# A change to a kernel

A Trainium2 kernel in Tile. Each change is traced through the code before it is run; then its result is given, and at the end why.

## The inputs

From the reference program:

~~~python
D_MODEL = 1024
BATCH = 1
SEQ = 256
DEPTH = 2
MEM_LEN = 256
HEAD_DIM = 64
LRU_WIDTH = 256
LRU_BLOCKS = 4
LRU_BLOCK = LRU_WIDTH // LRU_BLOCKS
CONV_WIDTH = 4
LRU_C = 8.0
FOX_HEADS = 8
FOX_WIDTH = FOX_HEADS * HEAD_DIM
RET_HEADS = 4
RET_WIDTH = RET_HEADS * HEAD_DIM
MIX_WIDTH = LRU_WIDTH + FOX_WIDTH + RET_WIDTH
SPLIT_SIZES = (LRU_WIDTH, LRU_WIDTH, FOX_WIDTH, FOX_WIDTH, FOX_WIDTH, FOX_HEADS, RET_WIDTH, RET_WIDTH, RET_WIDTH, RET_WIDTH)
IN_WIDTH = sum(SPLIT_SIZES)
CROSS_HEADS = 4
CROSS_HEAD_DIM = D_MODEL // CROSS_HEADS
D_FF = ((8 * D_MODEL + 3 * 256 - 1) // (3 * 256)) * 256
Q_BLOCK = 128
RET_CHUNK = 128
ROPE_THETA = 10000.0
EPS = 1e-6
kernel_name = 'hymba_style_lru_fox_retention_hybrid'
~~~

The reference program's inputs, by name, type and shape:

~~~text
x: float32 [1, 256, 1024]
mem: float32 [1, 256, 1024]
positions: int32 [1, 256]
pre_mix_g: float32 [2, 1024]
post_mix_g: float32 [2, 1024]
w_in: float32 [2, 1024, 3080]
conv_w: float32 [2, 4, 256]
conv_b: float32 [2, 256]
w_rg: float32 [2, 4, 64, 64]
b_rg: float32 [2, 256]
w_ig: float32 [2, 4, 64, 64]
b_ig: float32 [2, 256]
lru_lambda: float32 [2, 256]
fox_b_f: float32 [2, 8]
w_out: float32 [2, 1024, 1024]
pre_cross_g: float32 [2, 1024]
post_cross_g: float32 [2, 1024]
mem_norm_g: float32 [1024]
w_cq: float32 [2, 1024, 1024]
w_ck: float32 [2, 1024, 1024]
w_cv: float32 [2, 1024, 1024]
w_co: float32 [2, 1024, 1024]
pre_ffn_g: float32 [2, 1024]
post_ffn_g: float32 [2, 1024]
w_gate: float32 [2, 1024, 2816]
w_up: float32 [2, 1024, 2816]
w_down: float32 [2, 2816, 1024]
~~~

## The kernel

This version passes the check below. Parts that the changes do not touch are left out, as marked.

~~~python
import heapq
from contextlib import ExitStack
import ml_dtypes
import numpy as np
import concourse.bass as bass
import concourse.tile as tile
from concourse import mybir
from concourse._compat import with_exitstack
F32 = mybir.dt.float32
F32R = mybir.dt.float32r
BF16 = mybir.dt.bfloat16
I32 = mybir.dt.int32
AF = mybir.ActivationFunctionType
ALU = mybir.AluOpType
AX = mybir.AxisListType.X
P = 128
D = 1024
KC = D // P
SEQ = 256
NT = SEQ // P
DEPTH = 2
# ... lines 22 to 24 left out
NEG = -1e30
HD = 64
RAW_BUFS = 5
SPLIT_BUFS = 8
WORK_BUFS = 21
# ... lines 30 to 46 stand in the diff
G_MEM, G_CROSS, G_FFN = 16, 24, 40
L_CW, L_CB, L_BR, L_BI, L_LAM = 56, 72, 76, 80, 84
N_ROWS = 88
def _constants():
    i = np.arange(P)
    gamma = 1.0 - np.exp2(-5.0 - np.arange(4, dtype=np.float64))
    diff = np.arange(SEQ)[None, None, :] - i[:, None, None]
# ... lines 54 to 57 left out
    mask = np.concatenate([m, m, m, m, z, m, z, m, np.eye(P)], axis=1)
    f = [np.eye(P), i[:, None] <= i[None, :], np.ones((P, P)), dec.reshape(P, -1), inv]
    return [np.asarray(x, np.float32) for x in f], mask.astype(ml_dtypes.bfloat16)
def _pack(inp):
    (eye, tri, ones, dec, inv), mask = _constants()
    pack = np.zeros((P, C_END), np.float32)
    pack[:, C_ID:C_ID + P] = eye
    pack[:, C_TRI:C_TRI + P] = tri
    pack[:, C_ONE:C_ONE + P] = ones
    pack[:, C_DEC:C_INV] = dec
    pack[:, C_INV:C_BD] = inv
    pack[0:N_FIRST, C_R1:C_R1 + P] = inp["pre_mix_g"].reshape(-1, P)
    for r0, name in ((G_MEM, "mem_norm_g"), (G_CROSS, "pre_cross_g"), (G_FFN, "pre_ffn_g"), (L_CW, "conv_w"),
# ... lines 71 to 77 stand in the diff
        for h in range(2):
            bd[h, :, :, g, :, h, :] = w[:, :, h].transpose(2, 0, 1, 3)
    return pack, mask
def _pieces(total, bits):
    parts, rest = [], total
    for b in bits:
        q = np.floor(rest * 2.0 ** b) / 2.0 ** b
        parts.append(float(q))
        rest -= q
    parts.append(float(rest))
    return parts
def _span(ap):
    lo = ap.offset
    hi = lo + 1 + sum((n - 1) * abs(st) for st, n in list(ap.ap)[1:])
    return ap.tensor.name, lo, hi
def _size(ap):
    return int(np.prod(ap.shape[1:]))
class Flow:
    def __init__(self):
        self.clock = {"PE": 0.0, "ACT": 0.0, "DVE": 0.0, "POOL": 0.0, "DMA": 0.0}
        self.seq, self.tasks, self.pumps, self.written, self.hold = 0, [], [], {}, 0
        self.free = {}
    @property
    def now(self):
        return self.clock["PE"]
    def write(self, ap, t):
        name, lo, hi = _span(ap)
        old = [w for w in self.written.get(name, []) if not (lo <= w[0] and w[1] <= hi)]
        self.written[name] = old + [(lo, hi, t)]
    def ready(self, ap):
        name, lo, hi = _span(ap)
# ... lines 109 to 115 stand in the diff
    def _push(self, gen, wait):
        if isinstance(wait, (int, float)):
            at = self.now + wait
        else:
            at = max(self.ready(x) for x in (wait if isinstance(wait, list) else [wait]))
        self.seq += 1
        heapq.heappush(self.tasks, (at, self.seq, gen))
    def spawn(self, gen, wait=0.0):
        self._push(gen, wait)
        self.run()
    def run(self):
        while self.tasks and self.tasks[0][0] <= self.now:
            _, _, gen = heapq.heappop(self.tasks)
            wait = next(gen, None)
            if wait is not None:
                self._push(gen, wait)
# ... lines 132 to 135 left out
    def need(self, cond):
        while not cond():
            assert self.tasks, "nothing left that could bring this about"
            self.clock["PE"] = max(self.now, self.tasks[0][0])
            self.tick()
TABLES = {AF.Tanh: 0, AF.Exp: 0, AF.Sin: 1, AF.Sqrt: 2}
class Engine:
    def __init__(self, eng, name, flow):
        self.eng, self.name, self.flow, self.table = eng, name, flow, AF.Tanh
    def __getattr__(self, op):
        fn = getattr(self.eng, op)
        def call(*args, **kw):
            aps = [x for x in list(args) + [v for k, v in kw.items() if k not in ("out", "accum_out")]
                   if hasattr(x, "tensor")]
            outs = [kw[k] for k in ("out", "accum_out") if k in kw]
            if "out" not in kw:
                outs.append(aps.pop(0))
# ... lines 153 to 161 stand in the diff
            fn(*args, **kw)
        return call
    def cost(self, op, outs, ins, kw):
        n = max(_size(x) for x in outs + ins[:1])
        if self.name == "ACT":
            f = ([x for x in kw["funcs"] if x in TABLES] or [self.table])[0]
            load, self.table = 1.3 * (TABLES.get(f) != TABLES.get(self.table)), f
            return load + 0.1 + n * 0.833e-3 + 0.09 * ("accum_out" in kw) + 0.09 * (len(ins) > 1)
        if self.name == "POOL":
# ... lines 171 to 174 left out
            return 0.15 + n * (0.9e-3 if kw.get("op1") is not None else 3.4e-3)
        if op == "reciprocal":
            return 0.06 + n * 6.3e-3
        psum = any(x.space == bass.MemoryType.PSUM for x in outs + ins)
        one = op in ("tensor_copy", "tensor_scalar", "memset") and not psum
        return 0.13 + n * (0.52e-3 if one else 1.04e-3)
class Block:
    def __init__(self, src, n, nk, per=None):
        self.src, self.n, self.nk = src.rearrange("(c p) n -> p c n", p=P), n, nk
# ... lines 184 to 186 left out
        self.parts, self.uses = {}, {}
# ... lines 188 to 191 left out
def decoder(ctx: ExitStack, tc: tile.TileContext, a, out):
    nc = tc.nc
    flow = Flow()
    V, S, PO = Engine(nc.vector, "DVE", flow), Engine(nc.scalar, "ACT", flow), Engine(nc.gpsimd, "POOL", flow)
    SY = Engine(nc.sync, "SP", flow)
    cp = ctx.enter_context(tc.tile_pool(name="const", bufs=1))
    wp = ctx.enter_context(tc.tile_pool(name="weights", bufs=1))
    kp = ctx.enter_context(tc.tile_pool(name="work", bufs=1))
# ... lines 200 to 206 left out
    def work(shape, dt=F32, n="w"):
        return kp.tile(shape, dt, tag="w", name=nm(n), bufs=WORK_BUFS)
# ... lines 209 to 212 left out
    def const(shape, dt=F32, n="c"):
        return cp.tile(shape, dt, tag=nm(n), name=nm(n))
    def matmul(out_ap, lhsT, rhs, start, stop):
        nc.tensor.matmul(out_ap, lhsT, rhs, start=start, stop=stop)
        passes = 4 if lhsT.dtype == F32 else 1
        flow.issue("PE", max(_size(out_ap) * passes, 256) / 2400.0 + 0.003, [out_ap], [lhsT, rhs])
# ... lines 219 to 224 left out
    def root(out_ap, x, t, y):
        V.tensor_scalar(t.bitcast(I32), x.bitcast(I32), 1, None, op0=ALU.logical_shift_right)
        V.tensor_scalar(y.bitcast(I32), t.bitcast(I32), -1, 0x5F3759DF, op0=ALU.mult, op1=ALU.add)
        s = 1.0
        for _ in range(3):
            V.tensor_tensor(t, y, y, op=ALU.mult)
            V.tensor_tensor(t, t, x, op=ALU.mult)
            V.scalar_tensor_tensor(y, t, -3.0 * s * s, y, op0=ALU.add, op1=ALU.mult)
            s = -2.0 * s * s * s
        V.scalar_tensor_tensor(out_ap, y, 1.0 / s, x, op0=ALU.mult, op1=ALU.mult)
    def softplus(out_ap, x, n):
        ab, e, d, w, w2, q = (small([P, n], n=k) for k in ("ab", "e", "d", "aw", "aw2", "aq"))
        V.scalar_tensor_tensor(ab, x, -1.0, x, op0=ALU.mult, op1=ALU.max)
        S.activation(e, ab, AF.Exp, bias=0.0, scale=-1.0)
        PO.tensor_scalar(d, e, 2.0, None, op0=ALU.add)
        yield d
        V.reciprocal(d, d)
        PO.tensor_tensor(w, e, d, op=ALU.mult)
        PO.tensor_tensor(w2, w, w, op=ALU.mult)
        PO.tensor_scalar(q, w2, 2.0 / 17.0, 2.0 / 15.0, op0=ALU.mult, op1=ALU.add)
        for k in range(6, -1, -1):
            PO.tensor_tensor(q, q, w2, op=ALU.mult)
            PO.tensor_scalar(q, q, 2.0 / (2 * k + 1), None, op0=ALU.add)
        PO.tensor_tensor(q, q, w, op=ALU.mult)
        PO.tensor_scalar(ab, x, 0.0, None, op0=ALU.max)
        PO.tensor_tensor(out_ap, ab, q, op=ALU.add)
    def pick(out_ap, ins):
        c, r = flow.clock, max(flow.ready(x) for x in ins)
# ... lines 253 to 261 stand in the diff
        matmul(ps_ap, xl, wh, False, last)
    def half(ap, c):
        return ap[:, SEQ * c:SEQ * c + SEQ]
    def halves(ap, n=2):
        return ap.rearrange("p (c i) -> p c i", c=n)
    def transposes(src_list):
        b = bank("tr")
# ... lines 269 to 273 left out
    plan, at = [], {"load": 0, "split": 0, "slots": 0, "use": 0}
    spare = []
    freed = {"raw": [0.0] * RAW_BUFS, "split": [0.0] * SPLIT_BUFS}
    def columns(w, c0, n, per=None):
        b = Block(w[:, c0:c0 + n], n, KC, per)
        plan.extend((b, i) for i in range(KC // b.per))
        return b
    def rowblock(w, r0, ks, side=False):
        bs = []
        for k in ks:
            b = Block(w[r0 + k * P:r0 + (k + 1) * P, :], D, 1)
            b.side = side
# ... lines 286 to 293 stand in the diff
            flow.free[rv.tensor.name] = freed["raw"].pop(0)
# ... lines 295 to 300 stand in the diff
        side = spare and b.side
        if at["slots"] == SPLIT_BUFS and not side:
            return
        c = flow.clock
        idle = max(c["ACT"], flow.ready(b.parts[i]) - 0.5) < c["PE"] + SLACK and c["DVE"] < c["PE"] + 2 * SLACK
        lead = at["split"] - at["use"] - 1
        here = flow.ready(b.parts[i]) < c["PE"] + SLACK
        if force or (idle and not flow.hold) or (here and lead < (LEAD if not flow.hold else HOLD_LEAD)):
            m = b.per * b.n
            if side:
                b.slot = spare.pop()
                hi, lo = (kp.tile([P, D], F32R, tag=f"mt{x}{b.slot}", name=nm(x), bufs=1) for x in "hl")
            else:
# ... lines 314 to 321 stand in the diff
            at["split"] += 1
    def weights(b, k, total, sl=None):
        i = b.piece(k)
        while not isinstance(b.parts.get(i), tuple):
            before = dict(at)
            pump(True)
            assert before != at, "the stream of weights is stuck"
        at["use"] = max(at["use"], b.index[i])
        c = b.uses[i] = b.uses.get(i, 0) + 1
        if c == total * b.per:
            if b.slot is None:
                at["slots"] -= 1
                freed["split"].append(flow.now + 0.6)
            else:
                spare.append(b.slot)
        o = (k % b.per) * b.n
        lo_, hi_ = (0, b.n) if sl is None else (sl.start, sl.stop)
        return tuple(x[:, o + lo_:o + hi_] for x in b.parts[i])
    def project(x, b):
        q = bank("acc")
        for k in range(KC):
            wh, wl = weights(b, k, NT)
            mm3(q[:, 0:b.n], x[0][:, k, :], x[1][:, k, :], wh, wl, k == 0, k == KC - 1)
            flow.tick()
        return q
    def project_t(x, b):
        q = bank("acc")
        for c in range(2):
            for k in range(KC):
                wh, wl = weights(b, k, 2, slice(P * c, P * c + P))
                mm3(halves(half(q, c)), wh, wl, x[0][:, :, k, :], x[1][:, :, k, :], k == 0, k == KC - 1)
                flow.tick()
        return q
    X = [const([P, D], n="x") for _ in range(NT)]
# ... lines 356 to 362 stand in the diff
    identb = maskb[:, 1024:1024 + P]
    minus_half = const([P, 4], n="mh")
# ... lines 365 to 376 stand in the diff
        PO.dma_start(out=posi, in_=a["positions"][0].rearrange("(t p) -> p t", p=P))
        PO.dma_start(out=cst[:, C_DEC:C_END], in_=a["pack"][:, C_DEC:C_END])
        for t in range(NT):
            PO.dma_start(out=msrc[t], in_=a["mem"][0, t * P:(t + 1) * P, :])
        state["loaded"] = True
    def rotary_tables():
        posf = small([P, NT])
        V.tensor_copy(posf, posi)
        ang, n1, n2, s, s2, m = (work([P, NT, 32], n="ang") for _ in range(6))
        inv = cst[:, C_INV:C_BD]
        for t in range(NT):
            PO.tensor_scalar(ang[:, t, :], inv, posf[:, t:t + 1], None, op0=ALU.mult)
# ... lines 389 to 391 left out
        t1, t2, t3, t4, t5, t6 = _pieces(big, (-8, 0, 8, 16, 24))
        d1, d2, d3 = _pieces(two_pi, (8, 19))
        def rint(dst, src, f):
            PO.tensor_scalar(dst, src, f, magic, op0=ALU.mult, op1=ALU.add)
            PO.tensor_scalar(dst, dst, -magic, None, op0=ALU.add)
        def less(dst, src, n, part):
            PO.tensor_scalar(m, n, -part, None, op0=ALU.mult)
# ... lines 399 to 410 stand in the diff
        V.scalar_tensor_tensor(s2, s, -1.0, s, op0=ALU.mult, op1=ALU.max)
# ... lines 412 to 417 stand in the diff
        return g
    def pair(key):
        return tuple(kp.tile([P, NT, KC, P], F32R, tag=key + x, name=nm(key + x), bufs=1) for x in "hl")
    def mixed():
        return [tuple(kp.tile([P, KC, P], F32R, tag=f"mt{x}{t}", name=nm("mt" + x), bufs=1) for x in "hl")
                for t in range(NT)]
    xt_all, mem_all = pair("xt"), pair("mem")
# ... lines 425 to 431 stand in the diff
        xg = work([P, 4, P], n="xg")
        gb = cols[:, g0 + 4 * half:g0 + 4 * half + 4].unsqueeze(2).to_broadcast([P, 4, P])
        V.tensor_tensor(xg, quads(b), gb, op=ALU.mult)
        S.copy(h, xg)
        return l, xg, h
    def rest(l, xg, h):
        V.tensor_tensor(l, xg, h, op=ALU.subtract)
    def start_norm(nrm, pr, t):
        nrm.x = tuple(x[:, t] for x in pr)
        nrm.rs = small([P, 1], n="rstd")
    def scale_norm(nrm, src):
        ss = small([P, 1], n="ss")
        junk = kp.tile([P, D], BF16, tag="junk", name=nm("junk"), bufs=1)
        S.activation(junk, src, AF.Square, bias=0.0, scale=D ** -0.5, accum_out=ss)
        PO.tensor_scalar(ss, ss, EPS, None, op0=ALU.add)
        rsqrt(nrm.rs, ss)
# ... lines 448 to 464 stand in the diff
        for c in range(2):
            junk = kp.tile([P, D], BF16, tag="junk", name=nm("junk"), bufs=1)
            S.activation(junk[:, 0:512], dn[c], AF.Square, bias=0.0, scale=D ** -0.5, accum_out=sq[:, c:c + 1])
        y = [work([P, 512], n="y") for c in range(2)]
        for c, sl in enumerate(cut):
            V.tensor_tensor(y[c], dn[c], g[:, sl], op=ALU.mult)
        V.scalar_tensor_tensor(ss, sq[:, 0:1], eps, sq[:, 1:2], op0=ALU.add, op1=ALU.add)
        rsqrt(rs, ss)
        if not last:
            start_norm(nrm, xt_all, t)
        flow.hold += t in HOLD
        yield POST_WAIT
        for c, sl in enumerate(cut):
            V.scalar_tensor_tensor(X[t][:, sl], y[c], rs, X[t][:, sl], op0=ALU.mult, op1=ALU.add)
            if last:
                SY.dma_start(out=out[0, t * P:(t + 1) * P, sl], in_=X[t][:, sl])
        todo = []
        for c, sl in enumerate(cut if not last else []):
            yield X[t][:, sl]
            todo.append(flip_half(nrm, X[t], g0, c))
        for r in todo:
            rest(*r)
        flow.hold -= t in HOLD
        if last:
            nrm.done = 1
            return
        scale_norm(nrm, X[t])
    def rows_product(lhs, blocks, ks, ready, spawn_post, ahead=2):
        dn = [[None] * 2 for _ in range(NT)]
        def step(t, ki, c):
# ... lines 495 to 497 left out
            flow.need(lambda: ready(t, k))
            sl = slice(512 * c, 512 * c + 512)
            wh, wl = weights(blocks[ki], 0, 2 * NT, sl)
            mm3(dn[t][c], lhs[t][0][:, k, :], lhs[t][1][:, k, :], wh, wl, ki == 0, ki == KC - 1)
# ... lines 502 to 504 left out
                for c in range(2):
                    step(t, ki, c)
        late = range(ahead, KC)
        for t in range(NT):
            for ki, c in ([(ki, c) for c in range(2) for ki in late] if t < NT - 1 else
# ... lines 510 to 516 stand in the diff
        lf, cum, kT, qT = [None] * NT, [None] * NT, [None] * NT, [None] * NT
        rs = [None] * NT
        def use_fv_hi(t, q):
            S.activation(v[t][:, 256:512], q[:, 0:256], AF.Copy, bias=0.0, scale=rs[t])
            z, lf[t], cum[t] = small([P, 8], n="z"), small([P, 8], n="lf"), small([P, 8], n="cum")
            V.scalar_tensor_tensor(z, q[:, 256:264], rs[t], bf[:, l, :], op0=ALU.mult, op1=ALU.add)
            V.tensor_scalar(z, z, -1.0, None, op0=ALU.mult)
            yield from softplus(lf[t], z, 8)
# ... lines 525 to 530 left out
        def use_fv_lo(t, q):
            S.activation(v[t][:, 0:256], q[:, 0:256], AF.Copy, bias=0.0, scale=rs[t])
            got["v", t] = 1
            return
            yield
        def augmented(t, q, scale, c_col, sign, dst):
            aug = work([P, 8, 66], n="aug")
            qv = q.rearrange("p (h d) -> p h d", h=8)
            if scale is None:
# ... lines 540 to 546 stand in the diff
            yield aug
            for g in range(2):
                b = transposes([aug[:, 4 * g + j, :] for j in range(4)])
                r = work([P, 4, P], n="augT")
                S.copy(r[0:66], quads(b[0:66, :]))
                dst.append(r)
        def use_fk(t, q):
            kT[t] = []
            yield from augmented(t, q, None, 64, 1.0, kT[t])
            got["k", t] = 1
        def use_fq(t, q):
            qT[t] = []
            yield from augmented(t, q, HD ** -0.5, 65, -1.0, qT[t])
            while not all((x, s) in got for x in "kv" for s in range(t + 1)):
                yield 0.3
            if t > 0:
                while ("fo", t - 1) not in got:
                    yield 0.3
            yield from fox(t)
        def fox(t):
# ... lines 567 to 570 left out
            state = []
            def logits(g, hs):
# ... lines 573 to 584 left out
                for i in range(nh):
                    S.activation(e[:, i * w1:(i + 1) * w1], b[:, i * w1:(i + 1) * w1], AF.Exp,
                                 bias=mx[:, h0 + i:h0 + i + 1], scale=1.0, accum_out=rsum[:, h0 + i:h0 + i + 1])
# ... lines 588 to 612 left out
            V.reciprocal(ri, rsum)
            o = work([P, 8, HD], n="fo")
# ... lines 615 to 620 left out
            split(mt[t][0][:, 2:6, :], mt[t][1][:, 2:6, :], quads(tb))
            for k in range(2, 6):
                got["mt", t, k] = 1
        lxp, lyT = [None], [None]
        def use_lru(t, q):
            s = work([P, 512], n="lxy")
# ... lines 627 to 633 stand in the diff
            S.copy(lyT[0][:, :, t * P:(t + 1) * P], tb[:, 2:4, :])
            if t == NT - 1:
                yield from lru()
        def lru():
            x, ly = lxp[0], lyT[0]
            xc, g = work([P, 2, SEQ], n="xc"), work([P, 2, SEQ], n="lg")
            tr, ti = work([P, 2, SEQ], n="lr"), work([P, 2, SEQ], n="li")
            S.activation(g, ly, AF.Square, bias=0.0, scale=1.0)
            for c in range(2):
# ... lines 643 to 646 left out
                V.tensor_scalar(xc[:, c, :], x[:, c, 3:3 + SEQ], cw(3), cols[:, ob:ob + 1], op0=ALU.mult, op1=ALU.add)
                for j in range(3):
                    V.scalar_tensor_tensor(xc[:, c, :], x[:, c, j:j + SEQ], cw(j), xc[:, c, :], op0=ALU.mult,
                                           op1=ALU.add)
                yield 1.0
            PO.tensor_scalar(g, g, 0.044715, 1.0, op0=ALU.mult, op1=ALU.add)
            PO.tensor_tensor(g, g, ly, op=ALU.mult)
            yield xc
            for gate, dst in ((0, tr), (1, ti)):
                b = bank("gate")
                for c in range(2):
                    matmul(b[:, c * SEQ:(c + 1) * SEQ], bd[:, l, gate, c, :], xc[:, c, :], True, True)
                for c in range(2):
                    o = 4 * gate + 2 * l + c
                    S.activation(dst[:, c, :], b[:, c * SEQ:(c + 1) * SEQ], AF.Tanh, bias=hb[:, o:o + 1], scale=0.5)
# ... lines 662 to 678 stand in the diff
            V.scalar_tensor_tensor(u, ti, 1.0, xc, op0=ALU.add, op1=ALU.mult)
            S.activation(t2, t2, AF.Sqrt, bias=0.0, scale=-1.0)
            PO.tensor_tensor(u, u, r, op=ALU.mult)
            PO.tensor_tensor(u, u, t2, op=ALU.mult)
            yield u
            h = t2
            for c in range(2):
                V.tensor_tensor_scan(h[:, c, :], av[:, c, :], u[:, c, :], 0.0, op0=ALU.mult, op1=ALU.add)
            V.scalar_tensor_tensor(g, g, 1.0, ly, op0=ALU.add, op1=ALU.mult)
            yield [g, h]
            V.scalar_tensor_tensor(h, h, 0.5, g, op0=ALU.mult, op1=ALU.mult)
            yield h
            for t in range(NT):
                split(mt[t][0][:, 0:2, :], mt[t][1][:, 0:2, :], h[:, :, t * P:(t + 1) * P])
# ... lines 693 to 698 stand in the diff
            si = sinb[:, t, :].unsqueeze(1).to_broadcast([P, 8, 32])
            ab, rot = work([P, 2, 8, 32], n="rab"), work([P, 8, HD], n="rot")
            for lo, (f, g, op) in enumerate(((co, si, ALU.subtract), (si, co, ALU.add))):
                V.scalar_tensor_tensor(ab[:, 0], x1, rs[t], f, op0=ALU.mult, op1=ALU.mult)
                V.scalar_tensor_tensor(ab[:, 1], x2, rs[t], g, op0=ALU.mult, op1=ALU.mult)
                V.tensor_tensor(rot[:, :, 32 * lo:32 * lo + 32], ab[:, 0], ab[:, 1], op=op)
# ... lines 705 to 707 left out
            rT[t] = work([P, 4, P], n="rT")
            S.copy(rT[t], quads(tb))
            yield rT[t]
            for e in range(2):
# ... lines 712 to 717 left out
                s = work([P, 4, P], n="rsc")
# ... lines 719 to 726 left out
        def use_rvg(t, q):
# ... lines 728 to 734 left out
            while not (("sc", t) in got and all(("rv", s) in got for s in range(t + 1))):
# ... lines 736 to 743 left out
            V.tensor_reduce(mu, y, axis=AX, op=ALU.add)
            V.tensor_scalar(mu, mu, 1.0 / HD, None, op0=ALU.mult)
            yc, sq = work([P, 4, HD], n="yc"), work([P, 4, HD], n="ysq")
            V.tensor_tensor(yc, y, mu.unsqueeze(2).to_broadcast([P, 4, HD]), op=ALU.subtract)
            V.tensor_tensor(sq, yc, yc, op=ALU.mult)
            V.tensor_reduce(var, sq, axis=AX, op=ALU.add)
            V.tensor_scalar(var, var, 1.0 / HD, EPS, op0=ALU.mult, op1=ALU.add)
            rsqrt(rn, var)
            yield 0.0
            V.scalar_tensor_tensor(yc, rw[t].rearrange("p (h d) -> p h d", h=4), rh, yc, op0=ALU.mult, op1=ALU.mult)
            yield rn
            V.tensor_tensor(yc, yc, rn.unsqueeze(2).to_broadcast([P, 4, HD]), op=ALU.mult)
            yield yc
            yf = yc.rearrange("p h d -> p (h d)")
# ... lines 758 to 771 stand in the diff
        split(h, l, src)
        return h, l
    def memory_keys(blk, h):
        return parts(project_t(mem_all, blk["ck", h]), "mkT")
    def cross(xt, kt, blk):
        ot = mixed()
        got, v, et = {}, {}, {}
        def scores(h, q):
            qh, ql = parts(q, "cqT")
            yield [qh, ql] + list(kt[h])
            b = bank("clg")
            for t in range(NT):
                for c in range(2):
                    x = slice(SEQ * c + P * t, SEQ * c + P * t + P)
                    mm3(half(b, t), qh[:, x], ql[:, x], half(kt[h][0], c), half(kt[h][1], c), c == 0, c == 1)
            mx, rsum = small([P, 2], n="cmx"), small([P, 2], n="crs")
            V.tensor_reduce(mx, halves(b), axis=AX, op=ALU.max, negate=True)
            e = work([P, 512], n="ce")
            for t in range(NT):
                f = xt[t].by[1.0 / 16.0]
                V.tensor_tensor(mx[:, t:t + 1], mx[:, t:t + 1], f, op=ALU.mult)
                S.activation(half(e, t), half(b, t), AF.Exp, bias=mx[:, t:t + 1], scale=f, accum_out=rsum[:, t:t + 1])
# ... lines 794 to 830 left out
    def ffn(xt, blk, make_post):
        gt, got = {}, {}
        dn = [[None] * 2 for _ in range(NT)]
        def first():
# ... lines 835 to 860 left out
        def hidden(c):
# ... lines 862 to 864 left out
            V.tensor_tensor(halves(gs), halves(qg), got["rs"].unsqueeze(1).to_broadcast([P, 2, SEQ]), op=ALU.mult)
# ... lines 866 to 870 left out
            for t in range(NT):
                for k in range(2):
                    o = SEQ * k + P * t
                    gt[t, 4 + 2 * (c - 1) + k] = tuple(x[:, o:o + P] for x in (h, l))
        def step(t, k, cc):
# ... lines 876 to 878 left out
            wh, wl = weights(blk["down", k], 0, 2 * NT, slice(512 * cc, 512 * cc + 512))
            mm3(dn[t][cc], gt[t, k][0], gt[t, k][1], wh, wl, k == 0, k == FK - 1)
            flow.tick()
        first()
        spare.extend(range(NT))
        for c in range(1, FB):
            if c == FB - 1:
                spawn_post = make_post()
            hidden(c)
            for k in blk["down_at", c]:
# ... lines 889 to 891 left out
        late = blk["down_at", FB]
        for t in range(NT):
            for k, cc in ([(k, cc) for cc in range(2) for k in late] if t < NT - 1 else
                          [(k, cc) for k in late for cc in range(2)]):
# ... lines 896 to 927 stand in the diff
        transpose(tb[:, 0:N_ROWS - N_FIRST], rows2)
        V.tensor_copy(cols[:, N_FIRST:N_ROWS], tb[:, 0:N_ROWS - N_FIRST])
# ... lines 930 to 986 stand in the diff
        nrm = [Norm() for _ in range(NT)]
        rows_product(mt, b["out"], b["mix_ks"], ready, poster(g, nrm, G_CROSS + 8 * l))
        ot, ready = cross(nrm, kt, b)
        g = load_post("post_cross_g", l)
        nrm = [Norm() for _ in range(NT)]
        rows_product(ot, b["co"], list(range(KC)), ready, poster(g, nrm, G_FFN + 8 * l))
        nxt = [Norm() for _ in range(NT)]
        ffn(nrm, b, lambda: poster(load_post("post_ffn_g", l), nxt, G_MIX + 8 * (l + 1), last))
        nrm = nxt
    flow.need(lambda: all(n.done for n in nrm))
_INS = ["x", "mem", "positions", "post_mix_g", "w_in", "w_out", "post_cross_g", "w_cq", "w_ck", "w_cv", "w_co",
        "post_ffn_g", "w_gate", "w_up", "w_down"]
def kernel(**inputs):
    import concourse.bacc as bacc
    from concourse.bass_utils import run_bass_kernel_spmd
    nc = bacc.Bacc("TRN2", target_bir_lowering=False, num_devices=1)
    inputs = {n: np.asarray(v) for n, v in inputs.items()}
    data = {n: np.ascontiguousarray(inputs[n]) for n in _INS}
    data["pack"], data["mask"] = _pack(inputs)
# ... lines 1006 to 1014 left out
~~~

## The check

Each version is built for the chip and then run in the instruction-level simulator with its race detector on. The run must end, and the outputs must be finite and agree with the reference within bounds. A version can fail by a data race, a semaphore race, a deadlock, NaN or inf, wrong values, a read of memory that it has not written, or a refusal by the build. The simulator fills memory that was never written with NaN and refuses most reads of bytes that still belong to an earlier tile. Tile gives a tile its slot at its first write; tiles of one tag take their slots in the order in which the code first writes them, while other ready work may be reordered; a deadlock over slots is found when the kernel is built.

## Change 1, to the kernel above

~~~diff
--- before.py
+++ after.py
@@ -30,17 +30,18 @@
 PIECE = 1056
 SLACK = 1.6
 WARM = 7
+WARM2 = 4
 LEAD = 4
 LATE = 6
 HOLD = (0,)
 POST_WAIT = 0.0
-MEM_WAIT = 5.0
+MEM_AT = (40.0, 50.0)
 FK = DFF // P
 FB = 1 + (DFF - 512) // SEQ
 HOLD_LEAD = 1
 POOL_GAIN = 0.3
-C_ID, C_R1, C_FIRST = 0, 128, 256
-C_TRI, C_ONE, C_R2, C_BF, C_SOON = 256, 384, 512, 640, 656
+C_ID, C_R1, C_BF, C_FIRST = 0, 128, 256, 272
+C_TRI, C_ONE, C_R2, C_SOON = 272, 400, 528, 656
 C_DEC, C_INV, C_BD, C_END = 656, 1680, 1712, 2736
 G_MIX = 0
 N_FIRST = 16
@@ -71,7 +72,7 @@
                      (L_CB, "conv_b"), (L_BR, "b_rg"), (L_BI, "b_ig"), (L_LAM, "lru_lambda")):
         v = inp[name].reshape(-1, P)
         pack[r0 - N_FIRST:r0 - N_FIRST + v.shape[0], C_R2:C_R2 + P] = v
-    pack[:, C_BF:C_SOON] = inp["fox_b_f"].reshape(1, -1)
+    pack[:, C_BF:C_FIRST] = inp["fox_b_f"].reshape(1, -1)
     bd = pack[:, C_BD:C_END].reshape(2, 64, DEPTH, 2, 2, 2, 64)
     for g, name in enumerate(("w_rg", "w_ig")):
         w = inp[name].reshape(DEPTH, 2, 2, 64, 64)
@@ -109,7 +110,6 @@
         return max((t for a, b, t in self.written.get(name, []) if a < hi and lo < b), default=0.0)
     def issue(self, engine, cost, outs, ins, latency=0.15):
         start = max([self.clock[engine]] + [self.ready(x) for x in ins] + [self.free.get(o.tensor.name, 0.0) for o in outs])
-        if start > self.clock[engine] + 0.3 and self.clock[engine] > self.now - 1: print("STALL", engine, round(self.clock[engine],2), round(start - self.clock[engine],2), [getattr(o.tensor,"name","?") for o in outs], round(self.now,2))
         self.clock[engine] = start + cost
         for o in outs:
             self.write(o, start + cost + latency)
@@ -153,9 +153,12 @@
             if "dma" in op:
                 fn(*args, **kw)
                 f = self.flow
-                t = max(f.clock["DMA"], f.now, f.free.get(outs[0].tensor.name, 0.0) + 1.5)
+                if self.name == "POOL":
+                    f.issue("POOL", 1.05, [], [])
+                t = max(f.clock["DMA"], max(f.now, f.clock.get(self.name, 0.0),
+                                            f.free.get(outs[0].tensor.name, 0.0)) + 1.1)
                 f.clock["DMA"] = t + outs[0].nbytes() / 370e3
-                f.write(outs[0], f.clock["DMA"] + 2.0)
+                f.write(outs[0], f.clock["DMA"] + 1.3)
                 return
             cost = self.cost(op, outs, aps, dict(kw, funcs=[x for x in args if isinstance(x, AF)]))
             self.flow.issue(self.name, cost, outs, aps)
@@ -253,9 +256,15 @@
         kw = {"op": ALU.add}
         end = {e: max(c[e.name], r) + e.cost("tensor_tensor", [out_ap], ins, kw) for e in (V, PO)}
         return PO if end[PO] + POOL_GAIN < end[V] else V
-    def split(hi, lo, src, any_engine=False):
+    def split(hi, lo, src, any_engine=False, later=None):
+        def low(eng=None):
+            eng = eng or (pick(lo, [src, hi]) if any_engine else V)
+            eng.tensor_tensor(lo, src, hi, op=ALU.subtract)
         S.copy(hi, src)
-        (pick(lo, [src, hi]) if any_engine else V).tensor_tensor(lo, src, hi, op=ALU.subtract)
+        if later is None:
+            low()
+        else:
+            later.append(low)
     def mm3(ps_ap, xh, xl, wh, wl, first, last):
         matmul(ps_ap, xh, wh, first, False)
         matmul(ps_ap, xh, wl, False, False)
@@ -286,8 +295,34 @@
             plan.append((b, 0))
             bs.append(b)
         return bs
-    def pump(force=False):
-        while at["load"] < len(plan) and at["load"] - at["split"] < RAW_BUFS:
+    blks = []
+    for l in range(DEPTH):
+        b = {}
+        for name, c0, n in (("fv_hi", 1792, 264), ("fk", 1024, 512), ("lru", 0, 512), ("fv_lo", 1536, 256),
+                            ("fq", 512, 512), ("rqk", 2056, 512), ("rvg", 2568, 512)):
+            b[name] = columns(a["w_in"][l], c0, n, 2 if not blks and not b else None)
+        for h in (0, 1):
+            b["ck", h] = columns(a["w_ck"][l], SEQ * h, SEQ)
+        b["mix_ks"] = [0, 1, 2, 3, 4, 5, 6, 7]
+        b["out"] = rowblock(a["w_out"][l], 0, b["mix_ks"])
+        b["cv", 0] = columns(a["w_cv"][l], 0, 512)
+        for n, h in (("cq", 0), ("cq", 1), ("ck", 2), ("ck", 3), ("cq", 2), ("cq", 3)):
+            b[n, h] = columns(a["w_" + n][l], SEQ * h, SEQ)
+        b["cv", 1] = columns(a["w_cv"][l], 512, 512)
+        b["co"] = rowblock(a["w_co"][l], 0, range(KC))
+        rows = list(range(FK))
+        for c in range(FB):
+            c0, n = (0, 512) if c == 0 else (512 + SEQ * (c - 1), SEQ)
+            b["gate", c], b["up", c] = (columns(a[w][l], c0, n) for w in ("w_gate", "w_up"))
+            if c > 0:
+                b["down_at", c] = [k for k in range(2 * c + 2) if k in rows and k < FK - LATE]
+                rows = [k for k in rows if k not in b["down_at", c]]
+                b.update(zip([("down", k) for k in b["down_at", c]], rowblock(a["w_down"][l], 0, b["down_at", c], True)))
+        b["down_at", FB] = rows
+        b.update(zip([("down", k) for k in rows], rowblock(a["w_down"][l], 0, rows, True)))
+        blks.append(b)
+    def load(n):
+        while at["load"] < len(plan) and at["load"] - at["split"] < n:
             b, i = plan[at["load"]]
             raw = wp.tile([P, PIECE], F32, tag="raw", name=nm("raw"), bufs=RAW_BUFS)
             rv = raw[:, 0:b.per * b.n]
@@ -295,6 +330,8 @@
             SY.dma_start(out=rv.rearrange("p (c n) -> p c n", c=b.per), in_=b.src[:, i * b.per:(i + 1) * b.per, :])
             b.parts[i] = rv
             at["load"] += 1
+    def pump(force=False, later=None):
+        load(RAW_BUFS)
         if at["split"] == at["load"]:
             return
         b, i = plan[at["split"]]
@@ -314,8 +351,8 @@
                 hi, lo = (wp.tile([P, PIECE], F32R, tag=x, name=nm(x), bufs=SPLIT_BUFS) for x in ("hi", "lo"))
                 at["slots"] += 1
                 flow.free[hi.tensor.name] = flow.free[lo.tensor.name] = freed["split"].pop(0)
-            split(hi[:, 0:m], lo[:, 0:m], b.parts[i], True)
-            freed["raw"].append(flow.ready(lo))
+            split(hi[:, 0:m], lo[:, 0:m], b.parts[i], True, later)
+            freed["raw"].append(flow.ready(lo) or flow.ready(hi) + 2.0)
             b.parts[i] = (hi, lo)
             b.index = getattr(b, "index", {})
             b.index[i] = at["split"]
@@ -356,7 +393,7 @@
     cst = const([P, C_END], n="cst")
     ident, tri, ones = (cst[:, c:c + P] for c in (C_ID, C_TRI, C_ONE))
     rows1, rows2 = cst[0:N_FIRST, C_R1:C_R1 + P], cst[0:N_ROWS - N_FIRST, C_R2:C_R2 + P]
-    bf = cst[:, C_BF:C_SOON].rearrange("p (l h) -> p l h", l=DEPTH)
+    bf = cst[:, C_BF:C_FIRST].rearrange("p (l h) -> p l h", l=DEPTH)
     dec = cst[:, C_DEC:C_INV].rearrange("p (q e d i) -> p e d q i", q=2, e=2, d=2)
     bd = cst[:, C_BD:C_END].rearrange("p (l g c j) -> p l g c j", l=DEPTH, g=2, c=2)
     maskb = const([P, 1024 + P], BF16, n="maskb")
@@ -365,12 +402,16 @@
     cols = const([P, N_ROWS], n="cols")
     posi = const([P, NT], I32, n="posi")
     cosb, sinb = const([P, NT, 32], n="cos"), const([P, NT, 32], n="sin")
-    sp2, hb = const([P, 4], n="sp2"), const([P, 8], n="hb")
+    spl, hb = const([P, 8], n="spl"), const([P, 8], n="hb")
+    sp2, sp4 = spl[:, 0:4], spl[:, 4:8]
     S.dma_start(out=cst[:, 0:C_FIRST], in_=a["pack"][:, 0:C_FIRST])
     for c in range(2):
         SY.dma_start(out=X[0][:, 512 * c:512 * c + 512], in_=a["x"][0, 0:P, 512 * c:512 * c + 512])
+    load(2)
+    SY.dma_start(out=X[1], in_=a["x"][0, P:2 * P, :])
+    load(RAW_BUFS)
     PO.memset(minus_half, -0.5)
-    state = {"loaded": False}
+    state = {"loaded": False, "rotary": False}
     def late_loads():
         while not nrm[1].done:
             yield 0.5
@@ -399,12 +440,16 @@
             PO.tensor_tensor(dst, src, m, op=ALU.add)
         rint(n1, ang, 1.0 / big)
         less(s, ang, n1, t1)
+        yield s
         less(s, s, n1, t2)
         less(s, s, n1, t3)
+        yield s
         less(s2, s, n1, t4 + t5 + t6)
         rint(n2, s2, 1.0 / two_pi)
+        yield n2
         for n, part in ((n2, d1), (n1, t4), (n2, d2), (n1, t5), (n2, d3), (n1, t6)):
             less(s, s, n, part)
+            yield s
         lim = 3.1415925
         PO.tensor_scalar(s, s, lim, -lim, op0=ALU.min, op1=ALU.max)
         yield s
@@ -412,6 +457,7 @@
         V.tensor_scalar(s2, s2, -1.0, float(np.pi / 2), op0=ALU.mult, op1=ALU.add)
         S.activation(sinb, s, AF.Sin, bias=0.0, scale=1.0)
         S.activation(cosb, s2, AF.Sin, bias=0.0, scale=1.0)
+        state["rotary"] = True
     def load_post(name, l):
         g = kp.tile([P, D], F32, tag="gpost", name=nm("gpost"), bufs=1)
         PO.dma_start(out=g, in_=a[name][l].partition_broadcast(P))
@@ -425,7 +471,7 @@
     msrc = [kp.tile([P, D], F32, tag=f"mtl{t}", name=nm("msrc"), bufs=1) for t in range(NT)]
     class Norm:
         def __init__(self):
-            self.rs, self.by, self.done = None, {}, 0
+            self.rs, self.by, self.done, self.scaled = None, {}, 0, False
     def flip_half(nrm, src, g0, half):
         h, l = (x[:, 4 * half:4 * half + 4, :] for x in nrm.x)
         b = transposes([src[:, (4 * half + j) * P:(4 * half + j + 1) * P] for j in range(4)])
@@ -448,17 +494,10 @@
         for f in (0.5, 1.0 / 16.0):
             nrm.by[f] = small([P, 1], n="f")
             PO.tensor_scalar(nrm.by[f], nrm.rs, f, None, op0=ALU.mult)
+        nrm.scaled = True
         nrm.eps = small([P, 1], n="eps")
         PO.tensor_scalar(nrm.eps, ss, 4.0 * EPS, None, op0=ALU.mult)
         nrm.done = 1
-    def transpose_norm(nrm, src, g0, pr, t, wait=0.0):
-        start_norm(nrm, pr, t)
-        for half in range(2):
-            r = flip_half(nrm, src, g0, half)
-            rest(*r)
-            if wait:
-                yield wait
-        scale_norm(nrm, src)
     def post(t, dn, g, nrm, g0, last=False, eps=EPS):
         sq, ss, rs = small([P, 2], n="sq"), small([P, 1], n="ssp"), small([P, 1], n="rp")
         cut = [slice(512 * c, 512 * c + 512) for c in range(2)]
@@ -510,7 +549,7 @@
                           [(ki, c) for ki in late for c in range(2)]):
                 step(t, ki, c)
             spawn_post(t, dn[t])
-    def mixer(l, xt, blk):
+    def mixer(l, xt, blk, skew):
         mt = mixed()
         got = {}
         v = [work([P, 512], n="fv") for _ in range(NT)]
@@ -540,7 +579,7 @@
                 V.tensor_scalar(aug[:, :, 0:64], qv, rs[t], None, op0=ALU.mult)
             else:
                 V.tensor_scalar(aug[:, :, 0:64], qv, rs[t], scale, op0=ALU.mult, op1=ALU.mult)
-            PO.memset(aug[:, :, (129 - c_col):(130 - c_col)], 1.0)
+            V.memset(aug[:, :, (129 - c_col):(130 - c_col)], 1.0)
             while ("cum", t) not in got:
                 yield 0.3
             V.tensor_scalar(aug[:, :, c_col:c_col + 1], cum[t].unsqueeze(2), sign, None, op0=ALU.mult)
@@ -627,7 +666,7 @@
             S.activation(s, q, AF.Copy, bias=0.0, scale=rs[t])
             if t == 0:
                 lxp[0], lyT[0] = work([P, 2, SEQ + 3], n="lxp"), work([P, 2, SEQ], n="lyT")
-                PO.memset(lxp[0][:, :, 0:3], 0.0)
+                V.memset(lxp[0][:, :, 0:3], 0.0)
             yield s
             tb = quads(transposes([s[:, j * P:(j + 1) * P] for j in range(4)]))
             S.copy(lxp[0][:, :, 3 + t * P:3 + (t + 1) * P], tb[:, 0:2, :])
@@ -662,17 +701,18 @@
                 yield 0.6
             yield [tr, ti]
             S.activation(g, g, AF.Tanh, bias=0.0, scale=float(np.sqrt(2.0 / np.pi)))
-            t2 = work([P, 2, SEQ], n="t2")
+            t2, r = work([P, 2, SEQ], n="t2"), work([P, 2, SEQ], n="rec")
             for c in range(2):
-                f = sp2[:, 2 * l + c:2 * l + c + 1]
+                f, f2 = (x[:, 2 * l + c:2 * l + c + 1] for x in (sp2, sp4))
                 S.activation(t2[:, c, :], tr[:, c, :], AF.Tanh, bias=f, scale=f)
-            yield t2
-            d, r = work([P, 2, SEQ], n="ld"), work([P, 2, SEQ], n="rec")
-            PO.tensor_scalar(d, t2, -1.0, 1.0, op0=ALU.mult, op1=ALU.add)
-            for c in range(2):
-                yield d
-                V.reciprocal(r[:, c, :], d[:, c, :])
-            yield r
+                S.activation(r[:, c, :], tr[:, c, :], AF.Exp, bias=f2, scale=f2)
+            yield [t2, r]
+            d = work([P, 2, SEQ], n="ld")
+            PO.tensor_scalar(d, t2, 1.0, -1.0, op0=ALU.mult, op1=ALU.add)
+            PO.tensor_scalar(r, r, 0.5, 0.5, op0=ALU.mult, op1=ALU.add)
+            PO.tensor_tensor(d, d, r, op=ALU.mult)
+            yield d
+            V.scalar_tensor_tensor(r, d, 2.0, r, op0=ALU.add, op1=ALU.mult)
             av = tr
             V.scalar_tensor_tensor(av, t2, 1.0, r, op0=ALU.add, op1=ALU.mult)
             u = ti
@@ -693,6 +733,8 @@
                 got["mt", t, 0] = got["mt", t, 1] = 1
         rT, rv, rw, sc = [None] * NT, [None] * NT, [None] * NT, {}
         def use_rqk(t, q):
+            while not state["rotary"]:
+                yield 0.3
             qv = q.rearrange("p (h d) -> p h d", h=8)
             x1, x2 = qv[:, :, 0:32], qv[:, :, 32:64]
             co = cosb[:, t, :].unsqueeze(1).to_broadcast([P, 8, 32])
@@ -758,14 +800,19 @@
             tb = transposes([yf[:, j * P:(j + 1) * P] for j in range(2)])
             split(mt[t][0][:, 6:8, :], mt[t][1][:, 6:8, :], tb[:, 0:256].rearrange("p (c i) -> p c i", c=2))
             got["mt", t, 6] = got["mt", t, 7] = 1
-        for group in ([("fv_hi", use_fv_hi), ("fk", use_fk)], [("lru", use_lru)], [("fv_lo", use_fv_lo)],
-                      [("fq", use_fq)], [("rqk", use_rqk)], [("rvg", use_rvg)]):
+        def scaled(x, task):
+            while not x.scaled:
+                yield 0.3
+            yield from task
+        first = [("fv_hi", use_fv_hi), ("fk", use_fk)]
+        for group in ([first] if skew else [[x] for x in first]) + [
+                [("lru", use_lru)], [("fv_lo", use_fv_lo)], [("fq", use_fq)], [("rqk", use_rqk)], [("rvg", use_rvg)]]:
             for t in range(NT):
                 flow.need(lambda: xt[t].done)
                 rs[t] = xt[t].rs
                 for name, use in group:
                     q = project(xt[t].x, blk[name])
-                    flow.spawn(use(t, q))
+                    flow.spawn(scaled(xt[t], use(t, q)))
         return mt, lambda t, k: ("mt", t, k) in got
     def parts(src, n):
         h, l = work([P, 512], F32R, n=n + "h"), work([P, 512], F32R, n=n + "l")
@@ -896,32 +943,6 @@
                 step(t, k, cc)
             spawn_post(t, dn[t], xt[t])
         del spare[:]
-    blks = []
-    for l in range(DEPTH):
-        b = {}
-        for name, c0, n in (("fv_hi", 1792, 264), ("fk", 1024, 512), ("lru", 0, 512), ("fv_lo", 1536, 256),
-                            ("fq", 512, 512), ("rqk", 2056, 512), ("rvg", 2568, 512)):
-            b[name] = columns(a["w_in"][l], c0, n, 2 if not blks and not b else None)
-        for h in (0, 1):
-            b["ck", h] = columns(a["w_ck"][l], SEQ * h, SEQ)
-        b["mix_ks"] = [0, 1, 2, 3, 4, 5, 6, 7]
-        b["out"] = rowblock(a["w_out"][l], 0, b["mix_ks"])
-        b["cv", 0] = columns(a["w_cv"][l], 0, 512)
-        for n, h in (("cq", 0), ("cq", 1), ("ck", 2), ("ck", 3), ("cq", 2), ("cq", 3)):
-            b[n, h] = columns(a["w_" + n][l], SEQ * h, SEQ)
-        b["cv", 1] = columns(a["w_cv"][l], 512, 512)
-        b["co"] = rowblock(a["w_co"][l], 0, range(KC))
-        rows = list(range(FK))
-        for c in range(FB):
-            c0, n = (0, 512) if c == 0 else (512 + SEQ * (c - 1), SEQ)
-            b["gate", c], b["up", c] = (columns(a[w][l], c0, n) for w in ("w_gate", "w_up"))
-            if c > 0:
-                b["down_at", c] = [k for k in range(2 * c + 2) if k in rows and k < FK - LATE]
-                rows = [k for k in rows if k not in b["down_at", c]]
-                b.update(zip([("down", k) for k in b["down_at", c]], rowblock(a["w_down"][l], 0, b["down_at", c], True)))
-        b["down_at", FB] = rows
-        b.update(zip([("down", k) for k in rows], rowblock(a["w_down"][l], 0, rows, True)))
-        blks.append(b)
     mem = [Norm() for _ in range(NT)]
     def setup_rest():
         tb = bank("tr")
@@ -930,57 +951,82 @@
         neg = small([P, 4])
         V.tensor_scalar(neg, cols[:, L_LAM:L_LAM + 4], -1.0, None, op0=ALU.mult)
         yield from softplus(sp2, neg, 4)
+        PO.tensor_scalar(sp4, sp2, -4.0, None, op0=ALU.mult)
         PO.tensor_scalar(sp2, sp2, -2.0, None, op0=ALU.mult)
         V.tensor_scalar(hb, cols[:, L_BR:L_BR + 8], 0.5, None, op0=ALU.mult)
         while not state["loaded"]:
             yield 0.5
         yield [posi, cst[:, C_DEC:C_END]]
         yield from rotary_tables()
-        for m in range(NT):
-            yield MEM_WAIT
-            src = msrc[m]
-            start_norm(mem[m], mem_all, m)
-            scale_norm(mem[m], src)
-            yield mem[m].rs
-            S.activation(src, src, AF.Copy, bias=0.0, scale=mem[m].rs)
-            yield src
-            for c in range(2):
-                rest(*flip_half(mem[m], src, G_MEM, c))
-                yield 1.0
-            mem[m].done = 2
+    def memory_norm(m):
+        while not state["loaded"] or flow.now < MEM_AT[m]:
+            yield 0.5
+        src = msrc[m]
+        yield src
+        start_norm(mem[m], mem_all, m)
+        scale_norm(mem[m], src)
+        yield mem[m].rs
+        PO.tensor_scalar(src, src, mem[m].rs, 0.0, op0=ALU.mult, op1=ALU.add)
+        yield src
+        for c in range(2):
+            r = flip_half(mem[m], src, G_MEM, c)
+            yield r[-1]
+            rest(*r)
+            yield 0.5
+        mem[m].done = 2
     warm = kp.tile([P, 512], BF16, tag="junk", name=nm("warm"), bufs=1)
     V.memset(warm, 0.0)
     S.activation(small([P, 1], n="zero"), minus_half[:, 0:1], AF.Tanh, bias=0.0, scale=0.0)
     wb = bank("warm")
-    for i in range(WARM):
-        matmul(wb, warm[:, 0:P], warm, True, True)
+    def busy(n):
+        for i in range(n):
+            matmul(wb, warm[:, 0:P], warm, True, True)
+    busy(WARM)
     tb = bank("tr")
     transpose(tb[:, 0:N_FIRST], rows1)
     V.tensor_copy(cols[:, 0:N_FIRST], tb[:, 0:N_FIRST])
     flow.pumps.append(pump)
     nrm = [Norm() for _ in range(NT)]
     start_norm(nrm[0], xt_all, 0)
-    todo = [flip_half(nrm[0], X[0], G_MIX, 0)]
-    pump(True)
-    todo.append(flip_half(nrm[0], X[0], G_MIX, 1))
-    for h in todo:
-        rest(*h)
-    for i in range(4):
-        pump(True)
-    S.dma_start(out=X[1], in_=a["x"][0, P:2 * P, :])
-    PO.dma_start(out=cst[:, C_FIRST:C_SOON], in_=a["pack"][:, C_FIRST:C_SOON])
-    PO.dma_start(out=maskb, in_=a["mask"])
-    scale_norm(nrm[0], X[0])
-    flow.spawn(late_loads())
-    flow.spawn(transpose_norm(nrm[1], X[1], G_MIX, xt_all, 1, wait=1.0), X[1])
-    flow.spawn(setup_rest(), rows2)
+    first, lows = flip_half(nrm[0], X[0], G_MIX, 0), []
+    pump(True, lows)
+    second = flip_half(nrm[0], X[0], G_MIX, 1)
+    busy(WARM2)
+    rest(*first)
+    lows[0](V)
+    rest(*second)
+    for eng in (PO, V, PO):
+        pump(True, lows)
+        lows[-1](eng)
+    nrm[0].done = 1
+    def second_tile():
+        start_norm(nrm[1], xt_all, 1)
+        flow.hold += 1
+        todo = []
+        for c in range(2):
+            todo.append(flip_half(nrm[1], X[1], G_MIX, c))
+            yield 0.3
+        for r in todo:
+            rest(*r)
+        flow.hold -= 1
+        for t in range(NT):
+            for _ in range(t + 1):
+                pump(True)
+            scale_norm(nrm[t], X[t])
+        PO.dma_start(out=cst[:, C_FIRST:C_SOON], in_=a["pack"][:, C_FIRST:C_SOON])
+        PO.dma_start(out=maskb, in_=a["mask"])
+        flow.spawn(late_loads())
+        flow.spawn(setup_rest(), rows2)
+        for m in range(NT):
+            flow.spawn(memory_norm(m), 1.0)
+    flow.spawn(second_tile(), X[1])
     for l in range(DEPTH):
         b = blks[l]
         last = l == DEPTH - 1
         def poster(g, nxt, g0, last=False):
             return lambda t, dn, x=None: flow.spawn(
                 post(t, dn, g, nxt[t], g0, last, x.eps if x else EPS))
-        mt, ready = mixer(l, nrm, b)
+        mt, ready = mixer(l, nrm, b, l > 0)
         g = load_post("post_mix_g", l)
         flow.need(lambda: all(m.done == 2 for m in mem))
         kt = [memory_keys(b, h) for h in (0, 1)]
~~~

### Trace

1. The hunks in diff order.
- Constants: `WARM2` and `MEM_AT` added; `C_BF` moves to 256..272, `C_FIRST` to 272, `C_TRI`/`C_ONE`/`C_R2` to 272/400/528.
- `_pack`: fox bias written at `C_BF:C_FIRST`.
- `issue` loses a print; the DMA branch has a new time model.
- `split` may defer the `lo` subtract into a list.
- `blks` is built earlier; `load(n)` is cut out of `pump`.
- `bf` view moved; `sp2` becomes half of `spl`, with `sp4` beside it.
- `X[1]` loads on SY between weight loads.
- Rotary gains yields and `state["rotary"]`; `Norm.scaled` is new; `transpose_norm` goes.
- `mixer` takes `skew`; two memsets move from Pool to Vector.
- RG-LRU: the reciprocal is replaced by an Exp and one Newton step.
- `scaled` wraps each consumer.
- Memory norms become tasks; start-up is rewritten with `second_tile`.

2. Constant layout. Identity 0..128, rows1 128..256, bias 256..272 (16 columns = 2 layers x 8 heads), tri 272..400, ones 400..528, rows2 528..656, then `C_DEC` 656. The regions abut without overlap. `cst[:, 0:C_FIRST]` carries the bias, and `C_FIRST:C_SOON` carries tri, ones and rows2. The remainder comes from `late_loads`. Every column has one DMA.

3. Could tri, ones, rows2 or `maskb` be read before their DMA is written in the program? The DMAs stand in `second_tile`. Before it only `project` for t = 0 of `fv_hi` can run, which reads weights and `xt`. Its consumer is wrapped in `while not x.scaled`. `scaled` becomes true inside `second_tile`, in `scale_norm`, and no yield lies between that and the two `PO.dma_start` lines. `pump` starts no task. Consumers therefore come after the DMAs.

4. `second_tile` must run for the program to go on. `mixer` with `skew` false projects `fv_hi` for t = 0 (`nrm[0].done = 1` is set), then `flow.need(lambda: xt[1].done)` pops the task queue. `second_tile` is there, timed by `X[1]`. It sets `nrm[1].x`, transposes, then scales both norms, which sets `done`. `rs[1] = xt[1].rs` follows. `nrm` is rebound only after `mixer` returns, so the closure sees the first list.

5. Deferred `lo`. `load(2)` then `load(RAW_BUFS)` put 5 raw tiles in flight, popping 5 entries of `freed["raw"]`. The first `pump(True, lows)` loads none, copies `hi` of piece 0, and appends `flow.ready(hi) + 2.0`, since `ready(lo)` is 0. `lows[0](V)` is emitted before the next pump. That pump loads raw number 6, whose slot waits for piece 0's copy and subtract, both already emitted. Three further turns use PO, V, PO with `lows[-1]`, each just appended. Four splits, four subtracts: pieces 0 to 3 have both halves before any matmul. `pick` may already return Pool for this subtract, and its operands are in SBUF, which Pool may touch.

6. Split slots. `second_tile` forces 1 + 2 further pumps, so at most 7 of the 8 slots from forced splits; beyond that `at["slots"] == SPLIT_BUFS` returns. With `skew` false, `fv_hi` (264 columns, two per piece) holds 4 pieces over both t and frees them on the second trip. No shortage of slots arises there.

7. Moving `blks` up: `columns` and `rowblock` append to `plan` in the same order as before, and `FK`, `FB`, `LATE` are module globals. `load` reads `plan[0]` onward, now filled. Good.

8. RG-LRU values. With y = f(1 + tr), f = -2s, f2 = -4s, t2 = tanh y and E = exp 2y. `r` becomes 0.5E + 0.5, and 1/(1 - tanh y) = (1 + E)/2, so that is the seed. `d = (t2 - 1)*r` is near -1, and `(d + 2)*r` is the Newton step. The later `(t2 + 1)*r` is then a. `sp4` is computed from `sp2` before `sp2` is scaled by -2, on the same tiles, and Tile orders the write after the read. y is not positive, so Exp stays within 0..1. Scale and bias as [P,1] operands are legal by the Trainium skill's ScalarE page.

9. Who writes `sp4` and `hb` before `lru`? `setup_rest` is woken by `rows2`, has one yield inside softplus, and then writes both. `lru` in layer 0 follows about 25 us of projections and its own yields. By the printed clock, `setup_rest` comes well earlier. Closed by margin, not by a flag.

10. `memory_norm` reads `cols` from 16 on, written by `setup_rest`. It waits for `loaded`, for 40 or 50 us, and then for `src`. `rows2` was queued on the modelled DMA clock before `msrc`, so the heap pops `setup_rest` first. In-place `PO.tensor_scalar` with a pointer scalar is SBUF only. `rs` was written in `scale_norm`.

11. `msrc[t]` shares tag `mtl{t}`, one slot, with the mixer's low tiles. The first write of `mt[1][1]` may be emitted by `lru` near 45 us, before `memory_norm(1)` at 50. Can this cycle? The mixer write waits for the release of `msrc[1]`; the memory norm needs `junk`, small tiles, a "tr" bank and an `xg`. `lru`'s split reads `h` from SBUF, so it pins one work tile and no bank. `memory_norm` reads nothing made by the mixer. No cycle through the data is seen.

12. Work tag, 21 slots. Five of rotary's six tiles now live across yields. Near the same time come `v` 2, `kT` 4, `lxp`/`lyT` 2 and the RG-LRU seven: 21 with rotary's six, though not all live at once (`lxp` is last read before `d` is written), and a query `aug` would be another. A later tile would then wait for a slot. The exact interleaving rests on the emission clock, so the total cannot be formed.

13. `use_rqk` waits for `rotary` while holding an "acc" bank. Its later instructions need Vector, Scalar and Pool results of rotary, which uses no "acc" bank. The set of the flag follows both Sin writes, so `cosb`/`sinb` are written before the read.

14. `busy(WARM2)` rewrites `wb` with start set, and `warm` is read before the next `junk` tile is written. The moved `V.memset`s write slices of SBUF tiles that Vector can reach.

15. Forecast: no certain fault. The remaining risk is slot order under tags `w` and `mtl1`. The riskiest new access is the consumers' early read of `rs` and `maskb`, closed by `while not x.scaled` together with the unbroken run in `second_tile`. A pass is expected, with deadlock as the chief alternative.

Verdict before the run: it passes the check (chance of passing: 77 in 100).

### Result

The version passed the check.

## Why change 1 passed

A near version read memory that it had not written, or went out of bounds:

~~~text
RuntimeError: Attempt to read data for sbuf tensor cos16_79 (id: 13) accessed memory that's uninitialized
~~~

From that version to this one:

~~~diff
--- before.py
+++ after.py
@@ -36,5 +36,5 @@
 HOLD = (0,)
 POST_WAIT = 0.0
-MEM_AT = (35.0, 45.0)
+MEM_AT = (40.0, 50.0)
 FK = DFF // P
 FB = 1 + (DFF - 512) // SEQ
@@ -111,5 +111,4 @@
     def issue(self, engine, cost, outs, ins, latency=0.15):
         start = max([self.clock[engine]] + [self.ready(x) for x in ins] + [self.free.get(o.tensor.name, 0.0) for o in outs])
-        if start > self.clock[engine] + 0.3 and self.clock[engine] > self.now - 1: print("STALL", engine, round(self.clock[engine],2), round(start - self.clock[engine],2), [getattr(o.tensor,"name","?") for o in outs], round(self.now,2))
         self.clock[engine] = start + cost
         for o in outs:
@@ -413,5 +412,5 @@
     load(RAW_BUFS)
     PO.memset(minus_half, -0.5)
-    state = {"loaded": False}
+    state = {"loaded": False, "rotary": False}
     def late_loads():
         while not nrm[1].done:
@@ -459,4 +458,5 @@
         S.activation(sinb, s, AF.Sin, bias=0.0, scale=1.0)
         S.activation(cosb, s2, AF.Sin, bias=0.0, scale=1.0)
+        state["rotary"] = True
     def load_post(name, l):
         g = kp.tile([P, D], F32, tag="gpost", name=nm("gpost"), bufs=1)
@@ -734,4 +734,6 @@
         rT, rv, rw, sc = [None] * NT, [None] * NT, [None] * NT, {}
         def use_rqk(t, q):
+            while not state["rotary"]:
+                yield 0.3
             qv = q.rearrange("p (h d) -> p h d", h=8)
             x1, x2 = qv[:, :, 0:32], qv[:, :, 32:64]
~~~

The easiest place to break was the read of `cosb` in `use_rqk`. The changed code spreads `rotary_tables` over many turns of the `setup_rest` task: `yield s` after the first `less` and again after the third, `yield n2`, and a `yield s` after each of six reductions. The `S.activation(cosb, s2, AF.Sin, ...)` line is therefore emitted only when the modelled clock has worked through all of them. Meanwhile the projections go on, and a consumer spawned by `flow.spawn(scaled(xt[t], use(t, q)))` may be emitted first.

The rule comes from the code and the message together: the emitting order is the program order, and a read emitted ahead of the only write has no writer to be ordered behind. The near version's run stopped on `cos16_79`, uninitialized. That is the table made by `const([P, NT, 32], n="cos")`. The message does not name the reader; the flag that the repair adds holds only `use_rqk`, where `co` is the first table operand and the only printed read of `cosb`.

This version makes the order certain. `state["rotary"]` becomes true only after both Sin lines are emitted, and `while not state["rotary"]: yield 0.3` holds the reader until then. Tile then adds the wait on the data. In the kernel before the change no flag stood there either; the tables were emitted with fewer yields, so only the modelled clock put them first.

On a chip. No chip run of this version is shown, and a pass in the simulator leaves that open.

The trace in hindsight. The forecast was right, and step 13 decided it: "The set of the flag follows both Sin writes".

Step 5 is false in "before any matmul": `busy(WARM)` and `busy(WARM2)` emit 7 and 4 matmuls earlier; it holds for the matmuls on weights.

Step 15 is false in "The riskiest new access is the consumers' early read of `rs` and `maskb`": the near run failed on the cosine table.

Steps 9, 10, 11 and 12 rest on estimated emission times. The pass settles them for this build and the simulator: no slot deadlock under `w` or `mtl1`, and `sp4`, `hb` and `cols` were written before their reads. No printed flag closes those reads.

To carry over. When a generator that fills a shared table gains yields, check that each task reading the table waits on a flag set after the last write is emitted, because a modelled clock alone does not order the two.
